# A change to a kernel

A Trainium2 kernel in raw Bass. Each change is traced through the code before it is run; then its result is given, and at the end why.

## The inputs

From the reference program:

~~~python
D_MODEL = 1024
BATCH = 1
SEQ = 512
DEPTH = 1
DEC_BATCH = 8
DEC_SEQ = 8
PAST_LEN = 4096
PAGE_SIZE = 128
HEAD_DIM = 64
N_HEADS_A = 8
WIDTH_A = N_HEADS_A * HEAD_DIM
MOBA_BLOCK = 256
MOBA_TOPK = 3
Q_CHUNK = 128
N_HEADS_B = 8
WIDTH_B = N_HEADS_B * HEAD_DIM
D_DECAY_LORA = 64
D_AAA_LORA = 64
D_GATE_LORA = 128
RWKV_PROJ = 3 * WIDTH_B + D_DECAY_LORA + D_AAA_LORA + D_GATE_LORA
PROJ_W = 3 * WIDTH_A + RWKV_PROJ + 2 * D_MODEL
D_FF = 2816
CONV_W = 3
RMS_EPS = 1e-6
GN_EPS = 64e-5
SPLIT_IN = (WIDTH_A, 2 * WIDTH_A, 3 * WIDTH_A, 3 * WIDTH_A + RWKV_PROJ)
SPLIT_B = (WIDTH_B, 2 * WIDTH_B, 3 * WIDTH_B, 3 * WIDTH_B + D_DECAY_LORA, 3 * WIDTH_B + D_DECAY_LORA + D_AAA_LORA)
kernel_name = 'hybrid_moba_rwkv7_convffn_step'
~~~

The reference program's inputs, by name, type and shape:

~~~text
x_prompt: float32 [1, 512, 1024]
x_sample: float32 [8, 8, 1024]
cache_k: float32 [1, 320, 128, 8, 64]
cache_v: float32 [1, 320, 128, 8, 64]
page_table: int32 [8, 32]
state_wkv: float32 [1, 8, 8, 64, 64]
state_tshift: float32 [1, 8, 1792]
state_conv: float32 [1, 8, 2, 5632]
ln1_g: float32 [1, 1024]
w_in: float32 [1, 1024, 5376]
w_br_a: float32 [1, 512, 1024]
mu: float32 [1, 1792]
w0: float32 [1, 512]
w2: float32 [1, 64, 512]
a0: float32 [1, 512]
a2: float32 [1, 64, 512]
g2: float32 [1, 128, 512]
k_k: float32 [1, 512]
k_a: float32 [1, 512]
r_k: float32 [1, 8, 64]
lnx_g: float32 [1, 512]
lnx_b: float32 [1, 512]
w_br_b: float32 [1, 512, 1024]
w_o: float32 [1, 1024, 1024]
ln2_g: float32 [1, 1024]
w_up: float32 [1, 1024, 5632]
conv_w: float32 [1, 3, 5632]
conv_b: float32 [1, 5632]
w_down: float32 [1, 2816, 1024]
lnf_g: float32 [1024]
~~~

## The kernel

This version passes the check below. Parts that the changes do not touch are left out, as marked.

~~~python
from contextlib import ExitStack
import numpy as np
import concourse.bass as bass
from concourse import mybir
F32 = mybir.dt.float32
F32R = mybir.dt.float32r
I32 = mybir.dt.int32
ALU = mybir.AluOpType
ACT = mybir.ActivationFunctionType
AX = mybir.AxisListType
P = 128
D = 1024
# ... lines 13 to 20 left out
WA = 512
NPB = 1792 // P
NG = D // P
DFF = 2816
NF = DFF // P
# ... lines 26 to 29 left out
NBLK = PAST // BLK
PAIRS = DB // 2
PER = NBLK + 1
STEPS = PAIRS * PER
FILLS = PAIRS * NBLK
RING = 3
# ... lines 36 to 44 left out
C = 64
# ... lines 46 to 59 left out
W_DOWN = W_UP + 2 * NF
KH = NF // 2
# ... lines 62 to 129 left out
def fill_step(f):
    return PER * (f // NBLK) + 1 + f % NBLK
def step_fill(i):
    return NBLK * (i // PER) + i % PER - 1
def slot_of(f):
    return f % RING
def nth_fill(f):
    return f // RING + 1
# ... lines 138 to 160 left out
def layout():
# ... lines 162 to 164 left out
    for i in range(STEPS):
        for part in range(4):
            now += ((5, 2)[i % PER == 0], 0, (12, 4)[i % PER == 0] + (12, 3)[(i + 1) % PER == 0], 0)[part]
            for _ in range(1 + part % 2):
                k = a // 3 % 4 + 1
                if part % 2 and a < 3 * UNITS and (i, part) not in unit_at and unit_free <= now + 5 and 48 * a <= 3 * UNITS * (i + 1):
                    if (i, part) in chunk_at:
# ... lines 172 to 175 left out
                    unit_at[i, part] = a
# ... lines 177 to 179 left out
                elif n < STAGES and (i, part) not in chunk_at and chunk_free <= now + (5 if last_unit is None else 8) and now + weight_of(n)[0] / 2 <= 40 + 16.5 * (4 * i + part + 1):
# ... lines 181 to 185 left out
                    chunk_at[i, part] = n
# ... lines 187 to 190 left out
LAST_UNIT = max(i for i, part in UNIT_AT)
SAMPLE_END = max(i for (i, part), n in CHUNK_AT.items() if n < SAMPLE_POS * CHUNK_STAGES + SAMPLE_STAGES)
LAST_CHUNK = max(i for i, part in CHUNK_AT)
def fill_behind(i):
    return next(f for f in range(FILLS) if fill_step(f) - RING >= i)
EARLY_T = (NCH - 1) * C
LATE_T = T - EARLY_T
EARLY_AT = {(max(i for (i, part), n in CHUNK_AT.items() if n < SAMPLE_POS * CHUNK_STAGES) + 1 + k, 2): k for k in range(10)}
# ... lines 199 to 210 left out
def build(nc, xin, kvcache, pages, s0t, sshift, sconv, pvec, consts, lora, w_in, w_br, w_o, w_up, w_down,
          yT, kT_out, v_out, vs_out, wkvp, tsh_out, conv_out, wkvs):
    ctx = ExitStack()
    with ctx:
# ... lines 215 to 236 left out
        wh = [split_view(a, KT, P) for i, a in enumerate((42368, 43392, 10368))]
# ... lines 238 to 245 left out
        wuh = [split_view(13312 + 1024 * i, KT, P) for i in range(2)]
        hhl = split_view(18176, NF, T)
        WD_AT = (15360, 9216, 10624, 12032)
        wdh = [split_view(a, KH, P) for a in (16768, 37760, 39168, 40576)]
        wdl = [split_view(a, KH, P) for a in WD_AT]
# ... lines 251 to 253 left out
        def sems(name, n):
            return [sem(f"{name}{i}") for i in range(n)]
# ... lines 256 to 258 left out
        wr = [view(9216 + 1024 * i, KT, P) for i in range(4)]
        kvring = [view(a, 4, 2 * WA) for a in (17920, 4608, 8704)]
# ... lines 261 to 271 left out
        vp = view(2304, 4, WA)
        vsm = view(42368, WA)
# ... lines 274 to 300 left out
        lo = take(2 * WA)
        w2a2, g2 = lo[:, 0:WA], lo[:, WA:2 * WA]
# ... lines 303 to 320 left out
        hh = view(18176, NF, T)
        wd = [view(a, KH, P) for a in WD_AT]
        cu = [view(30848 + 608 * i, 608) for i in range(4)]
        cc = [view(33280 + 592 * i, 592) for i in range(4)]
        scv = view(35648, 2 * NF, DB * 2)
# ... lines 326 to 328 left out
        assert spare[3] + T <= BASE - 2 * NF * 18
        assert spare[8] + T <= at_pv and spare[10] + T <= at_tsh and spare[13] + T <= at_rs
        EARLY = len(spare)
        hhh = [split_view(a, T) for a in spare + [4608 + T * i for i in range(NF - EARLY)]]
# ... lines 333 to 336 left out
        cvo = view(BASE - 2 * NF * 18, 2 * NF, 18)
        ident, ones, bones, causal = (cst[:, CV[n]:CV[n] + P] for n in ("ident", "ones", "bones", "causal"))
        geps = cst[:, CV["geps"]:CV["geps"] + 1]
        spread = cst[:, CV["spread"]:CV["spread"] + P]
        reset = cst[:, CV["reset"]:CV["reset"] + T]
        cmp1 = view(places[5], NBLK, NBLK)
        cmp2 = cst[:, CV["reset"] + 240:CV["reset"] + 496].rearrange("p (a b) -> p a b", a=NBLK)
        stat = cst[:, CV["reset"]:CV["reset"] + 24 * 9 + 8]
        gsum = [stat[:, 24 * i:24 * i + NBLK] for i in range(2)]
        low = [stat[:, 24 * i:24 * i + PER] for i in range(2, 4)]
        esum = [stat[:, 24 * i:24 * i + PER] for i in range(4, 6)]
        bm, mb, wt = (stat[:, 24 * i:24 * i + PER] for i in range(6, 9))
        sc = stat[:, 216:224]
        tri = cst[:, CV["tri"]:CV["tri"] + 256].rearrange("p (a b) -> p a b", a=16)
        colm = cst[:, CV["colm"]:CV["colm"] + 512].rearrange("p (a b) -> p a b", a=DB)
        rowm = cst[:, CV["rowm"]:CV["rowm"] + DB]
        def mpair(name, at=0):
            a = CV[name] + at
            return cst[:, a:a + 128].rearrange("p (a o b) -> p a o b", a=2, o=1).to_broadcast([P, 2, HP, C])
        def mone(name, at=0):
            a = CV[name] + at
            return cst[:, a:a + 64].rearrange("p (o b) -> p o b", o=1).to_broadcast([P, HP, C])
        def pcol(name, i):
            if isinstance(i, int):
                return pv[:, PV[name] + i:PV[name] + i + 1]
            return pv[:, bass.ds(i + PV[name], 1)]
        def tile_of(w, i):
            if isinstance(i, int):
                return w[i]
            return w[bass.ds(i, 1)].rearrange("o p k n -> p (o k) n")
        def row_of(a, k):
            return a[k] if type(a) is list else a[:, k, :]
        def pair(b):
            return ps[:, 2 * b:2 * b + 2, 0:HALF]
        def lin(a):
            return a.rearrange("p (h n) -> p h n", h=2)
        def lin3(a):
            return a.rearrange("p o (h n) -> p (o h) n", h=2)
        def q4(bank, j=0):
            return ps[:, bank, 256 * j:256 * j + 256].rearrange("p (a b) -> p a b", a=HP)
        def q8(bank):
            return ps[:, bank, :].rearrange("p (c a b) -> p c a b", c=2, a=HP)
        def two_banks():
            return ps[:, 0:2, 0:2 * C].rearrange("p b (a n) -> p b a n", a=2)
        def by_bank(a):
            return a.rearrange("p (a b) n -> p b a n", b=2)
        def late(bank):
            return ps[:, bank, 0:HP * LATE_T].rearrange("p (a n) -> p a n", a=HP)
        def cols_of(c):
            return slice(SEQ, T) if c is None else slice(c * C, (c + 1) * C)
        def heads():
            for hp in range(HP):
                for half in range(2):
# ... lines 390 to 397 stand in the diff
        sq_ready, sq_used, ms_ready, rt_ready, xn_ready = (sem(n) for n in ("sq_ready", "sq_used", "ms_ready", "rt_ready", "xn_ready"))
        sq_sum = sem("sq_sum")
        p_tile, qk_out, v_tile, v_evac, u_ready, xm_done, tsh_done, qks_done, rs_ready, rs_turned = (sem(n) for n in (
            "p_tile", "qk_out", "v_tile", "v_evac", "u_ready", "xm_done", "tsh_done", "qks_done", "rs_ready", "rs_turned"))
        own = {n: sem("own_" + n) for n in ("shift", "attn", "prep", "chunk0", "loop", "gn", "dense", "norm", "chunk", "acc")}
        pr_rc, pr_sp, pr_kk = sem("kk_inverse"), sem("kk_spread"), sem("kk_normed")
        at_lg, at_mx, at_ex, at_pn, at_tp, at_tc, at_pv, at_oe = (sem(n) for n in (
            "at_logits", "at_max", "at_exp", "at_norm", "at_transposed", "at_pt", "at_pv", "at_out"))
        pr_sq, pr_ss, pr_mx, pr_rt, pr_r, pr_lin, pr_w, pr_sig, pr_exc, pr_exp, pr_b, pr_bp, pr_done = (sem(n) for n in (
            "kk_sq", "kk_ss", "kk_ms", "kk_rt", "r_decayed", "lora_act", "lora_mm", "lora_sig", "excl", "decays", "bonus_in", "bonus_mm", "prep_done"))
        ch_g, ch_ev, ch_amt, ch_x, ch_xe, ch_d, ch_te, ch_w, ch_we, ch_u, ch_ue, ch_y, ch_ye, ch_s, st_ready = (sem(n) for n in (
            "c_gram", "c_gram_out", "c_levels", "c_x", "c_x_out", "c_d", "c_t", "c_w", "c_w_out", "c_u", "c_u_out",
            "c_y", "c_y_out", "c_s", "state_ready"))
        ss_ex, ss_w, ss_we, ss_u, ss_ue, ss_y, ss_s, ss_st = (sem(n) for n in (
            "ss_exp", "ss_w", "ss_w_out", "ss_u", "ss_u_out", "ss_y", "ss_s", "ss_state"))
        sa_q, sa_lg, sa_lo, sa_gs, sa_ex, sa_tp, sa_tc, sa_pv, sa_oe, sa_m, sa_w, sa_ob, sa_ot, sa_oo = (sem(n) for n in (
            "s_q", "s_logits", "s_lowest", "s_gate_sum", "s_exp", "s_transposed", "s_pt", "s_pv", "s_o_out", "s_least", "s_weights",
            "s_o", "s_ot", "s_oa"))
        gn_mm, gn_dev, gn_sq, gn_rt, gn_nm, gn_aff, gn_out, yb_hi = (sem(n) for n in (
            "gn_mm", "gn_deviation", "gn_sq", "gn_rt", "gn_normed", "gn_affine", "gn_out", "yb_hi"))
        ga_mm, m_done, ga_sig, gn_rc = sem("gate_mm"), sem("m_done"), sem("gate_sigmoid"), sem("gn_inverse")
        ga_free = sems("gate_free", 4)
        o_mm, h_done = sem("o_mm"), sem("h_done")
        up_mm, up_ev, up_st, up_c0, up_cv, up_si, up_h, up_cp, up_z = (sem(n) for n in (
            "up_mm", "up_u", "up_state", "up_c0", "up_cv", "up_silu", "up_h", "up_conv_out", "up_zero"))
        dn_mm, y_done = sem("down_mm"), sem("y_done")
        stored = sem("stored")
        k_stored, ws_stored = sem("k_stored"), sem("wkvs_stored")
        N_STORES = 8
        block = ctx.enter_context(nc.Block())
        @block.sync
        def _(e):
            def w_tile(n):
                if n in (4, 5, 6, 7):
                    e.wait_ge(v_tile, 5 * (n // 2 - 1))
                elif n >= 8:
                    e.wait_ge(p_tile, n - 7)
                e.dma_start(wr[n % 4], w_in[IN_ORDER[n]]).then_inc(w_a[n % 4], 16)
            e.dma_start(pv[:, :], pvec).then_inc(s_pv, 16)
            for i in range(4):
                e.dma_start(x0[:, 2 * i:2 * i + 2, :], xin[:, 2 * i:2 * i + 2, :]).then_inc(s_x[i], 16)
                if i < 2:
                    w_tile(i)
            e.dma_start(cst[:, 0:256], consts[:, 0:256]).then_inc(s_c0, 16)
            w_tile(2)
            w_tile(3)
            e.dma_start(cst[:, 256:NCV], consts[:, 256:NCV]).then_inc(s_c1, 16)
            e.dma_start(shs[:, :, :], sshift).then_inc(s_c1, 16)
            e.dma_start(lo[:, :], lora).then_inc(s_c1, 16)
            e.dma_start(ptab[:, :], pages).then_inc(s_c1, 16)
            for n in range(NV, 14):
                w_tile(n)
            e.wait_ge(v_evac, 10)
            e.dma_start(v_out, vp[:, :, :]).then_inc(stored, 16)
            e.dma_start(vs_out, vsm[0:NS, :]).then_inc(stored, 16)
            for n in range(14, NV + NR + NQ):
                w_tile(n)
            e.wait_ge(tsh_done, NPB)
            e.dma_start(tsh_out, tsh[:, :, :]).then_inc(stored, 16)
            e.wait_ge(s_c1, 64)
            def fill(f):
                p, j = f // NBLK, f % NBLK
# ... lines 460 to 473 stand in the diff
                    e.wait_ge(k_stored, 16)
                    e.wait_ge(stored, 48)
                    e.dma_start(s0[:, :, :, :].rearrange("p a b c -> p (a b c)"), s0t).then_inc(s_s0, 16)
                elif f == STATES_OUT:
                    e.wait_ge(ss_st, HP)
                    e.dma_start(wkvs, s0[:, :, :, :].rearrange("p a b c -> p (a b c)")).then_inc(ws_stored, 16)
                elif f == X_IN:
                    e.wait_ge(ws_stored, 16)
                    e.dma_start(x[:, :, :], xin).then_inc(s_x[0], 16)
                elif f == GATES_IN:
                    e.wait_ge(st_ready, NCH + 1)
                    e.dma_start(wkvp, st[:, :, :].rearrange("p a b -> p (a b)")).then_inc(st_stored, 16)
                    for s in range(2):
                        e.dma_start(wrg[s], w_in[26 + 8 * s]).then_inc(w_g[s], 16)
                    e.dma_start(wrg[2], w_br[0]).then_inc(w_g[2], 16)
                fill(f)
                if f == 2:
                    e.wait_ge(qk_out, 2 * HP)
                    e.dma_start(kT_out, kf[:, :, :]).then_inc(k_stored, 16)
            for c in range(1, NG):
                for s in range(2):
                    e.wait_ge(ga_mm, gate_products(c - 1, s))
                    e.dma_start(wrg[s], w_in[c + (26 + 8 * s)]).then_inc(w_g[s], 16)
                if c > 1:
                    e.wait_ge(ga_mm, gate_products(c - 2, 2))
                e.dma_start(wrg[2 + c % 2], w_br[c]).then_inc(w_a[3] if c % 2 else w_g[2], 16)
            for i in range(KT):
                if i < 4:
                    e.wait_ge(ga_mm, gate_products(*((NG - 1, 0), (NG - 1, 1), (NG - 2, 2), (NG - 1, 2))[i]))
                elif i >= 4:
                    e.wait_ge(o_mm, i - 3)
                e.dma_start(wrg[i % 4], w_o[i]).then_inc(w_a[i % 4], 16)
            def up_tiles(it):
                for s in range(4):
                    if it == 0:
# ... lines 509 to 515 stand in the diff
            for it in range(1, NF // 2):
                up_tiles(it)
            for i, (c, h) in enumerate(HALVES):
                if 1 <= i < 4:
# ... lines 520 to 526 stand in the diff
                e.wait_ge(xn_ready, 2 * (i + 1))
                e.dma_start(yT[:, 2 * i:2 * i + 2, :], xn[:, 2 * i:2 * i + 2, :]).then_inc(stored, 16)
            e.wait_ge(k_stored, 16)
            e.wait_ge(ws_stored, 16)
            e.wait_ge(st_stored, 16)
            e.wait_ge(stored, 16 * N_STORES)
        @block.tensor
        def _(e):
            def split_product(outs, w, act, start, stop):
                wh_, wl_ = w
                for i, (lhs, rhs) in enumerate(((wh_, act[0]), (wh_, act[1]), (wl_, act[0]))):
                    for out, cols in outs:
                        ins = e.matmul(out, lhs, rhs[:, cols], start=(start and i == 0), stop=(stop and i == 2))
                return ins
            def halves_of(b):
                return [(ps[:, 2 * b + h, 0:HALF], slice(h * HALF, (h + 1) * HALF)) for h in range(2)]
            def padded_of(b):
                return [(ps[:, 2 * b, 0:256], slice(0, 256)), (ps[:, 2 * b + 1, 0:320], slice(256, T))]
            def project(outs, w, act, nk, done, k0=0, start=True, stop=True, a0=0, act_ready=None):
                for k in range(nk):
                    if act_ready is not None:
                        act_ready(a0 + k)
                    i = split_product(outs, (w[0][:, k0 + k, :], w[1][:, k0 + k, :]), (row_of(act[0], a0 + k), row_of(act[1], a0 + k)),
                                      start and k == 0, stop and k == nk - 1)
                i.then_inc(done, 1)
            def xn_split(n):
                def ready(k):
                    e.wait_ge((xs_even, xs_odd)[k % 2], n * (KT // 2) + k // 2 + 1)
                return ready
            halves = [slice(0, 64), slice(64, 128)]
            xs = (xh, xl)
            xs1 = (xh1, xl)
            def square_sums(n):
                e.wait_ge(sq_sum, 6 * (n + 1))
                e.wait_ge(sq_ready, (n + 1) * KT)
                for src, first in ((sqa[n], True), (sqs[n][1], False)):
                    for h in range(2):
                        i = e.matmul(ps[:, 6 + h, 0:HALF], ones, src[:, h * HALF:(h + 1) * HALF], start=first, stop=not first)
                i.then_inc(sq_used, 1)
            def v_product(j, t4, bank):
                t0 = t4 * P if t4 < 4 else T - P
                for k in range(KT):
                    for n, (a, w) in enumerate(((xh1, wvh), (xh1, wvl), (xl, wvh))):
                        i = e.matmul(ps[:, bank, 0:256], a[:, k, t0:t0 + P], w[j][:, :, k, :],
                                     start=(k == 0 and n == 0), stop=(k == KT - 1 and n == 2))
                i.then_inc(v_tile, 1)
            def first_product():
                e.wait_ge(w_hi, 2)
                for k in range(KT):
                    e.wait_ge(xh_ready, k + 1)
# ... lines 577 to 601 left out
            def lora_part(hp):
# ... lines 603 to 605 left out
                for w in range(2):
                    r = slice(64 * w, 64 * w + 64)
# ... lines 608 to 619 left out
            def key_norm(hp):
# ... lines 621 to 623 left out
                r = slice(32 * hp, 32 * hp + 32)
# ... lines 625 to 667 left out
            def values(u):
                hp, qt = unit_of(u)
                e.wait_ge(at_tc, u + 1)
                for k in range(qt + 1):
                    for h, r in enumerate(halves):
# ... lines 673 to 678 left out
            def gram(n, k):
# ... lines 680 to 692 left out
                for j, (lhs, rhs) in enumerate(ops):
# ... lines 694 to 714 left out
            def chunk_w(c):
                e.wait_ge(st_ready, c + 1)
                sA = AL[:, :, cols_of(c)]
                for a in range(2):
                    cols = slice(a * C, (a + 1) * C)
                    for b in range(2):
                        for r in halves:
                            e.matmul(ps[r, b, cols], sA[r, 2 * a + b, :], st[r, 2 * a + b, :], start=True, stop=False)
                    for b in range(2):
                        for r in halves:
                            i = e.matmul(ps[r, b, cols], mm1[r, 0, 2 * a + b, :], mkv[r, 1, 2 * a + b, :], start=False, stop=True)
# ... lines 726 to 732 left out
            def chunk_y(c):
# ... lines 734 to 742 left out
                for a in range(2):
                    cols = slice(a * C, (a + 1) * C)
                    for b in range(2):
                        for r in halves:
                            e.matmul(ps[r, b, cols], st[r, 2 * a + b, :], sR[r, 2 * a + b, :], start=True, stop=False)
                    state(2 * a)
                    for b in range(2):
                        for r in halves:
                            e.matmul(ps[r, b, cols], uu[r, 2 * a + b, :], mm1[r, 1, 2 * a + b, :], start=False, stop=False)
                    state_end(2 * a)
                    state(2 * a + 1)
                    for b in range(2):
                        for r in halves:
                            i = e.matmul(ps[r, b, cols], mkv[r, 1, 2 * a + b, :], mkv[r, 0, 2 * a + b, :], start=False, stop=True)
# ... lines 757 to 760 left out
            def sample_w(hp):
                if hp == 0:
                    e.wait_ge(s_s0, 16)
                cols = slice(hp * C, (hp + 1) * C)
                e.wait_ge(ss_ex, hp + 1)
                for b in range(DB):
                    for r in halves:
                        e.matmul(ps[r, 1, cols], ex[hp % 2][r, b, :], s0[r, hp, b, :], start=(b == 0), stop=False)
                for r in halves:
                    i = e.matmul(ps[r, 1, cols], mm1[r, 0, hp, :], mkv[r, 1, hp, :], start=False, stop=True)
# ... lines 771 to 775 left out
                    i = e.matmul(ps[r, 0, hp * C:(hp + 1) * C], tt[r, 1, hp, :], ww[r, hp, :], start=True, stop=True)
                i.then_inc(ss_u, 1)
            def sample_y(hp):
                e.wait_ge(ss_ue, 1)
                cols = slice(hp * C, (hp + 1) * C)
                e.wait_ge(ss_ex, HP + hp + 1)
                for b in range(DB):
                    for r in halves:
                        e.matmul(ps[r, 1, cols], s0[r, hp, b, :], ex[hp % 2][r, b, :], start=(b == 0), stop=False)
                for r in halves:
                    e.matmul(ps[r, 1, cols], mkv[r, 1, hp, :], mkv[r, 0, hp, :], start=False, stop=False)
                for r in halves:
                    i = e.matmul(ps[r, 1, cols], uu[r, hp, :], mm1[r, 1, hp, :], start=False, stop=True)
                i.then_inc(ss_y, 1)
            def sample_s(hp):
                exu, exv = (ex[2], ex[3]) if hp % 2 == 0 else (ex[0], ex[1])
                e.wait_ge(ss_ex, 2 * HP + hp + 1)
                if hp >= 2:
                    e.wait_ge(ss_st, hp - 1)
                for r in halves:
                    e.matmul(ps[r, 2 * (hp % 2), :], bk[r, 0, hp, :], exu[r, :, :], start=True, stop=False)
                for r in halves:
                    i = e.matmul(ps[r, 2 * (hp % 2), :], bk[r, 1, hp, :], exv[r, :, :], start=False, stop=True)
                i.then_inc(ss_s, 1)
            def sample_stage(k):
                if k < 4:
                    gram(SAMPLE_POS, k)
                elif k < 8:
                    (level_x, level_d)[k % 2](None, (k - 4) // 2)
                elif k < 12:
                    sample_w(k - 8)
                elif k == 12:
                    sample_u()
                elif k < 17:
                    sample_y(k - 13)
                else:
                    sample_s(k - 17)
            def qk_step(i):
                p, j = i // PER, i % PER
                if i == 0:
                    e.wait_ge(sa_q, 4)
                    e.wait_ge(qks_done, 2)
                else:
                    e.wait_ge(sa_ex, i)
                    e.wait_ge(sa_gs, i)
                if j == 0:
                    for s in range(2):
                        for hp in range(HP):
                            m_ = e.matmul(ps[32 * hp:32 * hp + 32, 7, 0:NS], qbd[:, (2 * p + s) * HP + hp, :], qks[:, HP + hp, :],
# ... lines 825 to 831 stand in the diff
                                          kvring[slot_of(f)][:, 2 * s:2 * s + 2, hp * PAGE:(hp + 1) * PAGE],
                                          start=(s == 0), stop=(s == 1))
                m_.then_inc(sa_lg, 1)
            def turn_step(i):
                e.wait_ge(sa_ex, i + 1)
                if i:
                    e.wait_ge(sa_tc, i)
                if i % PER == 0:
                    t_ = e.transpose(ps[0:NS, 5, 0:P], pe_[i % 2][:, 0:NS], ident)
                else:
                    for q in range(2):
                        t_ = e.transpose(ps[:, 5, q * P:(q + 1) * P], pe_[i % 2][:, q * P:(q + 1) * P], ident)
                t_.then_inc(sa_tp, 1)
            def pv_step(i):
                e.wait_ge(sa_tc, i + 1)
                if i:
                    e.wait_ge(sa_oe, i)
                if i > PER and i % PER == 12:
                    e.wait_ge(sa_oo, i // PER + 1)
                if i % PER == 0:
                    for s in range(2):
                        for hp in range(HP):
                            m_ = e.matmul(ps[32 * hp:32 * hp + 32, 6, 0:P], pT[i % 2][0:NS, 2 * s, 32 * hp:32 * hp + 32],
# ... lines 855 to 860 stand in the diff
                                          kvring[slot_of(f)][:, k, WA + hp * P:WA + (hp + 1) * P], start=(k == 0), stop=(k == 3))
                m_.then_inc(sa_pv, 1)
            def out_turn(p):
                e.wait_ge(sa_ob, p + 1)
                e.wait_ge(sa_oe, min(STEPS, PER * (p + 1) + 12))
                e.transpose(ps[:, 6, 0:P], acc[0], ident).then_inc(sa_ot, 1)
            def chunk_stage(n):
                if n is None:
                    return
                c, k = stage_of(n)
                if c is None:
                    sample_stage(k)
                elif k < 4:
                    gram(number(c), k)
                elif k < 14:
                    (level_x, level_d)[k % 2](c, (k - 4) // 2)
                else:
                    (chunk_w, chunk_u, chunk_y)[k - 14](c)
            def early_sums(hp, w, act):
                e.matmul(ps[:, 3 + hp % 2, 0:EARLY_T], w, act[:, 0:EARLY_T], start=True, stop=True).then_inc(gn_mm, 1)
            def early_norm(k):
                pair_ = range(2 * (k % 2), 2 * (k % 2) + 2)
                if k < 2:
                    e.wait_ge(ch_ye, NCH - 1)
                    e.wait_ge(at_oe, UNITS)
                    for hp in pair_:
                        if k:
                            e.wait_ge(gn_dev, hp - 1)
                        early_sums(hp, bones, R[:, hp, :])
                elif k == 3:
                    e.wait_ge(gn_sq, HP)
                    for hp in range(HP):
                        i = e.matmul(ps[32 * hp:32 * hp + 32, 3, 0:EARLY_T], bones[:, 48:80], dsq[:, hp, 0:EARLY_T], start=True, stop=True)
                    i.then_inc(gn_mm, 1)
                elif k in (6, 7):
                    e.wait_ge(gn_rc, 2)
                    for hp in pair_:
                        if k == 7:
                            e.wait_ge(gn_nm, hp - 1)
                        r = slice(32 * hp, 32 * hp + 32)
                        early_sums(hp, spread[r, :], knr[r, :])
                elif k in (8, 9):
                    for hp in pair_:
                        if k == 8:
                            e.wait_ge(gn_nm, hp + 3)
                        else:
                            e.wait_ge(gn_out, hp - 1)
                        early_sums(hp, g2[:, hp * P:(hp + 1) * P], gd)
            def late_norm(k):
# ... lines 910 to 922 left out
                elif k == 4:
                    e.wait_ge(gn_rc, 3)
                    for hp in range(HP):
                        r = slice(32 * hp, 32 * hp + 32)
# ... lines 927 to 932 left out
            def end_work(i, part):
                if (i, part) in EARLY_AT:
                    early_norm(EARLY_AT[i, part])
                if (i, part) in LATE_AT:
                    late_norm(LATE_AT[i, part])
                if (i, part) in GATE_AT:
                    gate_part(0, *GATE_AT[i, part])
# ... lines 940 to 998 left out
            for q in range(2 * NF):
# ... lines 1000 to 1007 left out
                project(padded_of(s), (wuh[s % 2], wl[s]), xs, KT, up_mm, act_ready=xn_split(2) if q == 0 else None)
# ... lines 1009 to 1011 left out
            for i, (c, h) in enumerate(HALVES):
                e.wait_ge(w_lo, W_DOWN + i + 1)
                if h == 0:
                    if c < 3:
                        e.wait_ge(up_ev, 2 * NF - 3 + c)
                    else:
                        e.wait_ge(y_done, c - 2)
                project(halves_of(c % 3), (wdh[i % 4], wdl[i % 4]), (hhh, hhl), KH, dn_mm, start=(h == 0), stop=(h == 1),
                        a0=KH * h, act_ready=(lambda k: e.wait_ge(hh_lo, k + 1)) if c == 0 else None)
            e.wait_ge(up_ev, 2 * NF)
            square_sums(2)
        @block.scalar
        def _(e):
# ... lines 1025 to 1031 left out
            def w_split(hi, raw, arrived, n):
                e.wait_ge(arrived, n)
                e.activation(hi[:, :, :], raw, ACT.Copy).then_inc(w_hi, 1)
            def w_next(n):
                hi = wvh[n // 2][:, n % 2] if n < NV else wh1[n % 2]
                w_split(hi, wr[n % 4], w_a[n % 4], 16 * (n // 4 + 1))
# ... lines 1038 to 1052 left out
            def lora_out(hp):
                for w, (dst, name) in enumerate(((AL, "w0"), (BE, "a0"))):
# ... lines 1055 to 1113 left out
            def o_out(i):
                if i >= OPS:
                    e.wait_ge(own["acc"], i - OPS + 1)
                e.wait_ge(sa_pv, i + 1)
# ... lines 1118 to 1121 left out
            def pt_out(i):
                e.wait_ge(sa_tp, i + 1)
                if i >= 2:
                    e.wait_ge(sa_pv, i - 1)
                if i % PER == 0:
                    for s in range(2):
                        mine = slice(16 * s, 16 * s + 16)
# ... lines 1129 to 1172 left out
            def end_work(i, part):
                if (i, part) in EARLY_AT:
                    early_norm(EARLY_AT[i, part])
                if (i, part) in LATE_AT:
                    late_norm(LATE_AT[i, part])
                if part == 2 and LAST_CHUNK < i <= LAST_CHUNK + KT // 2:
# ... lines 1179 to 1182 left out
                if part == 2 and i in (STEPS - 5, STEPS - 4):
# ... lines 1184 to 1186 left out
                    w_split(wh[s], wrg[s], w_g[s], 16)
                if (i, part) == (STEPS - 3, 2):
                    e.wait_ge(sa_pv, STEPS - 2)
                    e.activation(oah[:, :, 0:SEQ], oa[:, :, 0:SEQ], ACT.Copy).then_inc(oa_hi, 1)
                if (i, part) == (STEPS - 2, 2):
                    e.wait_ge(sa_pv, STEPS - 1)
                    e.wait_ge(gn_out, HP + 1)
                    for hp in range(HP):
                        e.activation(ybh[:, hp, :], yb[:, hp, :], ACT.Copy).then_inc(yb_hi, 1)
                if (i, part) == (STEPS - 1, 0):
                    w_split(wh[2], wrg[2], w_g[2], 16)
            exp_step(0)
            for i in range(STEPS):
                pt_out(i)
                attention(UNIT_AT.get((i - 1, 3)))
                chunk_copies(CHUNK_AT.get((i, 0)))
                end_work(i, 0)
                chunk_copies(CHUNK_AT.get((i, 1)))
                attention(UNIT_AT.get((i, 1)))
                o_out(i)
                if i + 1 < STEPS:
                    exp_step(i + 1)
                chunk_copies(CHUNK_AT.get((i, 2)))
                end_work(i, 2)
                chunk_copies(CHUNK_AT.get((i, 3)))
                if i > PER and i % PER == 2:
                    weights(i // PER - 1)
            w_split(wh[0], wrg[0], w_g[0], 32)
            weights(PAIRS - 1)
            def gate_sigmoid(c, s):
                e.wait_ge(ga_free[s], c + 1)
                e.activation(gt[c % 2][s], gt[c % 2][s], ACT.Sigmoid).then_inc(ga_sig, 1)
            for c in range(NG):
                for s in range(2):
                    gate_sigmoid(c, s)
                    if c + 1 < NG and c + s:
                        w_split(wh[s], wrg[s], w_g[s], 16 * (c + 2))
                if c == 0:
                    e.wait_ge(sa_ot, PAIRS)
                    e.wait_ge(st_stored, 16)
                if c + 1 < NG:
                    if c % 2:
                        w_split(wbh[0], wrg[2], w_g[2], 8 * (c + 3))
                    else:
                        w_split(wbh[1], wrg[3], w_a[3], 8 * (c + 14))
            def h_out(c):
                e.wait_ge(h_done, c + 1)
                e.activation(xh[:, c, :], x[:, c, :], ACT.Copy, scale=pcol("ln2", c)).then_inc(xh_ready, 1)
                square_part(1, c)
            for i in range(KT):
                if i < 3:
                    e.wait_ge(ga_mm, gate_products(*((NG - 1, 0), (NG - 1, 1), (NG - 2, 2))[i]))
                else:
                    e.wait_ge(o_mm, i - 2)
# ... lines 1241 to 1250 stand in the diff
                e.wait_ge(up_h, j + 1)
                e.activation(hhh[j], hh[:, j, :], ACT.Copy).then_inc(hh_hi, 1)
            for q in range(2 * NF):
                s, j = q % 4, q // 2
                col = j + NF * (q % 2)
                e.wait_ge(up_ev, q + 1)
                e.wait_ge(up_st, q + 1)
                if q >= 4:
                    e.wait_ge(up_h, j - 1)
# ... lines 1260 to 1268 stand in the diff
                elif 1 <= j <= EARLY:
                    hh_split(j - 1)
            for j in range(EARLY, NF):
# ... lines 1272 to 1278 stand in the diff
                    square_part(2, c)
            root(2)
        @block.gpsimd
        def _(e):
            def w_split(n, lo, raw, hi):
                e.wait_ge(w_hi, n + 1)
                e.tensor_tensor(lo[:, :, :], raw, hi[:, :, :], ALU.subtract).then_inc(w_lo, 1)
            def w_next(n):
                if n < NV:
                    w_split(n, wvl[n // 2][:, n % 2], wr[n % 4], wvh[n // 2][:, n % 2])
                else:
                    w_split(n, wl[n % 4], wr[n % 4], wh1[n % 2])
            def square_sum(n, k):
                e.wait_ge(sq_ready, n * KT + k + 1)
                if k > 1:
                    e.wait_ge(sq_sum, 6 * n + k - 1)
                e.tensor_tensor(sqa[n], sqa[n], sqs[n][k % 2], ALU.add).then_inc(sq_sum, 1)
            def last_rows(m_):
                e.wait_ge(u_ready, m_ + 1)
                e.tensor_copy(tsh[:, IN_ORDER[NV + m_] - 12, :], ub[m_ % 2][:, 512:593].rearrange("p (b n) -> p b n", n=9)[:, :, 0]).then_inc(tsh_done, 1)
            def decayed(hp):
                up_to = tmp[4 * (hp % 2) + 2]
                e.wait_ge(pr_b, hp + 1)
                e.wait_ge(pr_exp, 2 * hp + 2)
                e.tensor_copy(lc[:, hp, 0:8], up_to[:, 0:SEQ].rearrange("p (c n) -> p c n", n=C)[:, :, C - 1])
                e.tensor_copy(lc[:, hp, 8:16], up_to[:, SEQ:T].rearrange("p (c n) -> p c n", n=DT)[:, :, DT - 1])
                e.tensor_tensor(R[:, hp, :], R[:, hp, :], up_to, ALU.mult).then_inc(pr_r, 1)
            for n in range(6):
                w_next(n)
            for m_ in range(NR + NQ):
                if m_ < NR:
                    last_rows(m_)
                if m_ + 2 < NR + NQ:
                    w_next(NV + m_ + 2)
                if m_ in (15, 17, 19):
                    decayed((m_ - 15) // 2)
                elif m_ == 18:
                    e.wait_ge(qk_out, HP)
                    e.tensor_copy(qks[:, 0:HP, :], qf[:, :, SEQ:T]).then_inc(qks_done, 1)
            e.wait_ge(qk_out, 2 * HP)
            e.tensor_copy(qks[:, HP:2 * HP, :], kf[:, :, SEQ:T]).then_inc(qks_done, 1)
            decayed(HP - 1)
            def stage(n):
                e.wait_ge(ch_ev, n * 5 + 1)
                if n:
                    e.wait_ge(ch_x, products(chunk_of(n)))
                for l in range(LEVELS - 1):
                    i = e.tensor_tensor(amt[:, l, :, :], aa[:, 1, :, :], mone("lvl", 128 + 64 * l), ALU.mult)
                i.then_inc(ch_amt, 1)
            for n in range(NCH + 1):
                stage(n)
            for n in range(3 * NG):
                c, s = n // 3, n % 3
                if s < 2:
                    w_split(W_GATE + n, wlg[s], wrg[s], wh[s])
                else:
                    w_split(W_GATE + n, wlg[2 + c % 2], wrg[2 + c % 2], wbh[c % 2])
            for i in range(KT):
                w_split(W_OUT + i, wlg[i % 4], wrg[i % 4], wh[i % 3])
                if i >= 4:
                    square_sum(1, i - 3)
            w_split(W_UP, wl[0], wr[0], wuh[0])
            square_sum(1, KT - 3)
            square_sum(1, KT - 2)
            w_split(W_UP + 1, wl[1], wr[1], wuh[1])
# ... lines 1344 to 1348 left out
            for q in range(2 * NF):
                s, j = q % 4, q // 2
                col = j + NF * (q % 2)
# ... lines 1352 to 1359 left out
                if n < 2 * NF:
                    w_split(W_UP + n, wl[n % 4], wr[n % 4], wuh[n % 2])
                else:
                    w_split(W_UP + n, wdl[n - 2 * NF], wd[n - 2 * NF], wdh[n - 2 * NF])
            for i in range(2, 2 * KT + 4):
                if i < 2 * KT:
                    w_split(W_DOWN + i, wdl[i % 4], wd[i % 4], wdh[i % 4])
# ... lines 1367 to 1369 left out
        def _(e):
# ... lines 1371 to 1409 left out
            for j in range(2):
                cols = slice(256 * j, 256 * j + 256)
                for t4 in range(5):
                    bank = ((0, 1, 2, 3, 4), (6, 7, 0, 1, 2))[j][t4]
                    e.wait_ge(v_tile, 5 * j + t4 + 1)
                    if t4 < 4:
                        e.tensor_scalar(vp[:, t4, cols], ps[:, bank, 0:256], rsc[:, t4:t4 + 1], None, ALU.mult).then_inc(v_evac, 1)
                    else:
# ... lines 1418 to 1420 left out
                        e.tensor_copy(vsm[0:NS, cols], d).then_inc(v_evac, 1)
# ... lines 1422 to 1483 left out
            for m_ in range(NR + NQ):
# ... lines 1485 to 1516 left out
                if m_ == 19:
                    e.wait_ge(qks_done, 1)
                    for half in range(2):
                        r = slice(64 * half, 64 * half + 64)
# ... lines 1521 to 1611 left out
            def low_step(i):
                p, j = i // PER, i % PER
                e.wait_ge(sa_lg, i + 1)
# ... lines 1615 to 1672 left out
            def o_rows(p):
                e.wait_ge(sa_ot, p + 1)
                for half in range(2):
                    r = slice(64 * half, 64 * half + 64)
# ... lines 1677 to 1731 left out
            def early_norm(k):
# ... lines 1733 to 1738 left out
                elif k in (4, 5):
                    e.wait_ge(gn_rt, 1)
                    cols = slice((k - 4) * (EARLY_T // 2), (k - 3) * (EARLY_T // 2))
                    e.reciprocal(knr[:, cols], knr[:, cols]).then_inc(gn_rc, 1)
# ... lines 1743 to 1770 left out
            def end_work(i, part):
                if (i, part) in EARLY_AT:
                    early_norm(EARLY_AT[i, part])
                if (i, part) in LATE_AT:
                    late_norm(LATE_AT[i, part])
                if part == 2 and LAST_CHUNK < i <= LAST_CHUNK + KT // 2:
# ... lines 1777 to 1782 left out
                if (i, part) == (STEPS - 2, 0):
                    e.wait_ge(oa_hi, 1)
                    e.tensor_tensor(oal[:, :, 0:SEQ], oa[:, :, 0:SEQ], oah[:, :, 0:SEQ], ALU.subtract).then_inc(oa_split, 1)
                if (i, part) == (STEPS - 1, 0):
# ... lines 1787 to 1789 left out
                if (i, part) == (STEPS - 1, 2):
                    e.wait_ge(sa_pv, STEPS - 1)
# ... lines 1792 to 1873 left out
            def taps(q):
                s, j = q % 4, q // 2
                col = j + NF * (q % 2)
# ... lines 1877 to 1893 left out
            for q in range(2 * NF):
# ... lines 1895 to 1900 left out
            gated(NF - 1)
            for j in range(EARLY, NF):
# ... lines 1903 to 1908 left out
_ARGS = ["xin", "kvcache", "pages", "s0t", "sshift", "sconv", "pvec", "consts", "lora", "w_in", "w_br", "w_o", "w_up", "w_down"]
_OUTS = [("yT", (P, KT, T)), ("kT", (P, HP, T)), ("v", (P, 4, WA)), ("vs", (NS, WA)), ("wkvp", (P, HP * HD)),
         ("tsh", (P, NPB, 9)), ("conv", (P, 2 * NF, 18)), ("wkvs", (P, HP * DB * HD))]
def kernel(**inputs):
# ... lines 1913 to 1915 left out
    def tiles(w, nk, cols=None):
        w = w if cols is None else w[:, cols[0]:cols[1]]
# ... lines 1918 to 1923 left out
    d = {
        "xin": xt.T.reshape(KT, P, T).transpose(1, 0, 2),
        "kvcache": np.concatenate([a["cache_k"][0].transpose(0, 2, 3, 1).reshape(npool, HP, P, PAGE).transpose(0, 2, 1, 3)
                                   .reshape(npool, P, WA), a["cache_v"][0].reshape(npool, PAGE, WA)], axis=2),
# ... lines 1928 to 1930 left out
        "sconv": a["state_conv"][0].transpose(2, 0, 1).reshape(2 * NF, P, DB * 2).transpose(1, 0, 2),
# ... lines 1932 to 1935 left out
        "w_in": tiles(a["w_in"][0], KT),
        "w_br": np.concatenate([tiles(a["w_br_a"][0], HP), tiles(a["w_br_b"][0], HP)], axis=2),
        "w_o": tiles(a["w_o"][0], KT),
        "w_up": tiles(a["w_up"][0], KT),
        "w_down": tiles(a["w_down"][0], NF),
# ... lines 1941 to 1953 left out
    k = o["kT"].transpose(2, 1, 0).reshape(T, WA)
    v = o["v"].transpose(1, 0, 2).reshape(SEQ, WA)
# ... lines 1956 to 1965 left out
~~~

## The check

Each version is built for the chip and then run in the instruction-level simulator with its race detector on. The run must end, and the outputs must be finite and agree with the reference within bounds. A version can fail by a data race, a semaphore race, a deadlock, NaN or inf, wrong values, a read of memory that it has not written, or a refusal by the build. The simulator fills memory that was never written with NaN and refuses most reads of bytes that still belong to an earlier tile. The race detector takes semaphore waits and drains, with what follows from them, as order. Queue order serves between TensorE's matmuls and transposes, except in the row-tile case below; on another engine it does not order a compute instruction's write after an earlier compute instruction's read, whatever the distance. It also counts as data races, when nothing orders them, two engines on one PSUM bank and 32-partition quadrant, reads included; two matmuls from different row tiles of one tiling mode into one bank and quadrant; and two Pool instructions in which different Q7 cores both read or both write the same 16 partitions, the cores being counted from each operand's start partition. A wait on an engine's compute instruction covers its earlier compute instructions. Most reads of SBUF or PSUM bytes last written under another tensor's name are refused, padding included.

## Change 1, to the kernel above

~~~diff
--- before.py
+++ after.py
@@ -390,8 +390,8 @@
                     yield hp, slice(64 * half, 64 * half + 64)
         s_c0, s_c1, s_pv, s_s0 = (sem(n) for n in ("ones_in", "const_in", "params_in", "states_in"))
         s_x = sems("x_in", 4)
-        kv_fill = sems("kv_fill", RING)
-        w_a, w_g, w_u, w_d = sems("w_in", 4), sems("w_gate", 3), sems("w_up", 4), sems("w_down", 4)
+        k_fill, v_fill = sems("k_fill", RING), sems("v_fill", RING)
+        w_a, w_g, w_ud = sems("w_in", 4), sems("w_gate", 3), sems("w_up_down", 4)
         w_hi, w_lo, xh_ready, xs_even, xs_odd, hh_hi, hh_lo, yb_split, oa_split, st_stored = (sem(n) for n in (
             "w_hi", "w_lo", "xn_hi", "xn_lo_even", "xn_lo_odd", "hh_hi", "hh_lo", "yb_split", "oa_split", "state_stored"))
         oa_hi = sem("oa_hi")
@@ -460,14 +460,16 @@
                 found = [nc.values_load_multi_w_load_instructions(
                     ptab[0:1, (2 * p + s) * NPG + 2 * j:(2 * p + s) * NPG + 2 * j + 2], engines=(mybir.EngineType.SP,),
                     min_val=0, max_val=kvcache.shape[0] - 1)[1] for s in range(2)]
-                if f >= RING:
-                    e.wait_ge(sa_pv, fill_step(f - RING) + 1)
-                elif f == 0:
+                if f == 0:
                     e.wait_ge(p_tile, NR + NQ)
-                for s in range(2):
-                    for a, pg in enumerate(found[s]):
-                        e.dma_start(kvring[slot_of(f)][:, 2 * s + a, :],
-                                    kvcache[bass.ds(pg, 1)].rearrange("o p n -> p (o n)")).then_inc(kv_fill[slot_of(f)], 16)
+                for part, filled in ((0, k_fill), (1, v_fill)):
+                    if f >= RING:
+                        e.wait_ge((sa_lg, sa_pv)[part], fill_step(f - RING) + 1)
+                    cols = slice(part * WA, (part + 1) * WA)
+                    for s in range(2):
+                        for a, pg in enumerate(found[s]):
+                            e.dma_start(kvring[slot_of(f)][:, 2 * s + a, cols],
+                                        kvcache[bass.ds(pg, 1)].rearrange("o p n -> p (o n)")[:, cols]).then_inc(filled[slot_of(f)], 16)
             for f in range(FILLS):
                 if f == STATES_IN:
                     e.wait_ge(at_oe, UNITS)
@@ -509,7 +511,7 @@
                         e.wait_ge(o_mm, (1, 6, 6, 1)[s])
                     else:
                         e.wait_ge(up_mm, it * 4 + (s - 3))
-                    e.dma_start(wr[s], tile_of(w_up, it * 2 + (s // 2 + NF * (s % 2)))).then_inc(w_u[s], 16)
+                    e.dma_start(wr[s], tile_of(w_up, it * 2 + (s // 2 + NF * (s % 2)))).then_inc(w_ud[s], 16)
             up_tiles(0)
             e.wait_ge(o_mm, KT)
             e.dma_start(scv[:, :, :], sconv).then_inc(s_s0, 16)
@@ -520,7 +522,7 @@
                     e.wait_ge(up_mm, 2 * NF - 3 + i)
                 elif i >= 4:
                     e.wait_ge(dn_mm, i - 3)
-                e.dma_start(wd[i % 4], w_down[c][:, h * KH:(h + 1) * KH, :]).then_inc(w_d[i % 4], 16)
+                e.dma_start(wd[i % 4], w_down[c][:, h * KH:(h + 1) * KH, :]).then_inc(w_ud[i % 4], 16)
             e.wait_ge(up_cp, 2 * NF)
             e.dma_start(conv_out, cvo[:, :, :]).then_inc(stored, 16)
             for i in range(4):
@@ -825,7 +827,7 @@
                                           start=(s == 0), stop=(s == 1))
                 else:
                     f = step_fill(i)
-                    e.wait_ge(kv_fill[slot_of(f)], 64 * nth_fill(f))
+                    e.wait_ge(k_fill[slot_of(f)], 64 * nth_fill(f))
                     for s in range(2):
                         for hp in range(HP):
                             m_ = e.matmul(ps[32 * hp:32 * hp + 32, 7, 0:BLK], qbd[:, (2 * p + s) * HP + hp, :],
@@ -855,6 +857,7 @@
                                           vsm[0:NS, hp * P:(hp + 1) * P], start=(s == 0), stop=(s == 1))
                 else:
                     f = step_fill(i)
+                    e.wait_ge(v_fill[slot_of(f)], 64 * nth_fill(f))
                     for k in range(4):
                         for hp in range(HP):
                             m_ = e.matmul(ps[32 * hp:32 * hp + 32, 6, 0:P], pT[i % 2][:, k, 32 * hp:32 * hp + 32],
@@ -1241,10 +1244,10 @@
                 w_split(wh[i % 3], wrg[i % 4], w_a[i % 4], 16 * (i // 4 + 1 + (7, 7, 6, 10)[i % 4]))
                 if i >= 3:
                     h_out(i - 3)
-            w_split(wuh[0], wr[0], w_u[0], 16)
+            w_split(wuh[0], wr[0], w_ud[0], 16)
             h_out(KT - 3)
             h_out(KT - 2)
-            w_split(wuh[1], wr[1], w_u[1], 16)
+            w_split(wuh[1], wr[1], w_ud[1], 16)
             h_out(KT - 1)
             root(1)
             def hh_split(j):
@@ -1260,9 +1263,9 @@
                 e.activation(cc[s], cu[s][:, 2:594], ACT.Identity, bias=pcol("cb", col), scale=pcol("cw2", col)).then_inc(up_c0, 1)
                 n = q + 2
                 if n < 2 * NF:
-                    w_split(wuh[n % 2], wr[n % 4], w_u[n % 4], 16 * (n // 4 + 1))
+                    w_split(wuh[n % 2], wr[n % 4], w_ud[n % 4], 16 * (n // 4 + 1))
                 else:
-                    w_split(wdh[n - 2 * NF], wd[n - 2 * NF], w_d[n - 2 * NF], 16)
+                    w_split(wdh[n - 2 * NF], wd[n - 2 * NF], w_ud[n - 2 * NF], 8 * NF + 16)
                 if q % 2:
                     e.wait_ge(up_cv, q + 1)
                     e.activation(cc[s], cc[s], ACT.Silu).then_inc(up_si, 1)
@@ -1272,7 +1275,7 @@
                 hh_split(j)
             for i in range(2, 2 * KT + 4):
                 if i < 2 * KT:
-                    w_split(wdh[i % 4], wd[i % 4], w_d[i % 4], 16 * (i // 4 + 1))
+                    w_split(wdh[i % 4], wd[i % 4], w_ud[i % 4], 8 * NF + 16 * (i // 4 + 1))
                 if i >= 4 and HALVES[i - 4][1]:
                     c = HALVES[i - 4][0]
                     e.wait_ge(y_done, c + 1)
~~~

### Trace

1. The hunks in order.
 - Semaphores: `kv_fill` (3) becomes `k_fill` and `v_fill` (3 each). `w_u` and `w_d` (4 each) become `w_ud` (4).
 - `fill(f)` on SP: each page is loaded in two column halves. The K half waits on `sa_lg`, the V half on `sa_pv`.
 - `up_tiles`: increments `w_ud[s]` instead of `w_u[s]`.
 - The w_down load loop: increments `w_ud[i % 4]` instead of `w_d[i % 4]`.
 - `qk_step`: waits `k_fill`. `pv_step`: gains a wait on `v_fill`.
 - ScalarE: the waits for the up tiles now use `w_ud`. The waits for the down tiles use `w_ud` with the base `8 * NF`.

2. Semaphore count and DMA operands. The count moves by +3 and -4, so it falls by one. With `cols` = 0:512 or 512:1024, the destination `kvring[slot][:, 2 * s + a, cols]` is [128, 512]. The source `kvcache[...].rearrange("o p n -> p (o n)")[:, cols]` is also [128, 512], in 2 KiB runs. Shapes match, and the last dimension is contiguous. `found` is computed once and used for both halves in the same call.

3. Do the halves match the readers? `qk_step` reads `hp * PAGE:(hp + 1) * PAGE` for hp 0..3, which is columns 0 to 511. `pv_step` reads `WA + hp * P`, which is columns 512 to 1023. K readers see only K bytes and V readers only V bytes, so each wait covers what its matmul reads.

4. Counts of the fills. Each fill makes four DMAs per half, each adding 16, so 64 per fill and half. Fill 0 goes to slot 0 with target 64. Fill 3 goes to slot 0 with target 128. Fill 63 goes to slot 0 with nth_fill 22 and target 1408. Both waits ask for the full total.

5. Reuse of a slot. Fill 3's K half waits `sa_lg >= fill_step(0) + 1` = 2, that is, the `qk_step(1)` matmuls that read slot 0's K. Those were issued after their own `k_fill` wait for 64, so fill 3's increments cannot meet that wait. Fill 3's V half waits `sa_pv >= 2`, that is, `pv_step(1)`, which now waits `v_fill` 64 first. A middle fill, f = 32, has fill_step(29) = 17*1+1+13 = 31 and waits for 32 on both. Both halves are ordered, write after read and increment after wait.

6. Could the SP queue block? K(f) needs `sa_lg` of a step three fills back, which is an earlier event than the `sa_pv` that used to be awaited. V(f) waits exactly what the old code waited for both halves. No new cycle appears: `pv_step` of fill f waits V(f), which depends only on `pv_step` of fill f-3. After each fill SP has still observed the same `sa_pv` value as formerly, so later SP loads lose no order.

7. Arithmetic of `w_ud`. NF = 22, so `up_tiles(it)` runs for it = 0..10. Each slot gets 11 increments of 16, which is 176 = 8 * NF. The first down tile in a slot should then bring 192 = `8 * NF + 16`, and tile i = 15 should bring 176 + 16 * 4 = 240. The targets are right as sums.

8. Can a wait on `w_ud` be met by different increments? Among the up tiles: tile n + 4 in slot s is loaded after `e.wait_ge(up_mm, it * 4 + (s - 3))`. For tile 4 that is up_mm >= 1, so product 0 is complete. Product 0 uses `wuh[0]`, which ScalarE made after its wait `w_ud[0] >= 16`. The next increment is ordered after that wait. For tile 40 SP waits up_mm >= 37, so product 36 is done and tile 36's wait (160) has passed. This part closes.

9. The boundary between up tiles and down tiles. The down loop reads:
 `if 1 <= i < 4: e.wait_ge(up_mm, 2 * NF - 3 + i)`, `elif i >= 4: e.wait_ge(dn_mm, i - 3)`, then `dma_start(wd[i % 4], ...).then_inc(w_ud[i % 4], 16)`.
 For i = 1 the wait is up_mm >= 42, so product 41 is done and tile 41's wait in slot 1 has passed. For i = 2 it is 43 and for i = 3 it is 44, which cover tiles 42 and 43. For i >= 4, `dn_mm` covers the previous down half in the slot. For i = 0 neither branch applies, so the DMA has no wait of its own. The memory allows it: `WD_AT[0]` = 15360 lies past `wr` (9216 to 13312) and `wuh` (13312 to 15360).

10. What orders wd[0]'s increment against ScalarE's wait for tile 40? SP's last wait before it is in `up_tiles(10)`, s = 3: 40 + 0 = 40, so product 39 is done. Tile 40 was issued on SP three DMAs earlier, after up_mm >= 37. ScalarE awaits it in its loop at q = 38, n = 40: `w_split(wuh[0], wr[0], w_ud[0], 16 * (40 // 4 + 1))`, that is `w_ud[0] >= 176`, after `e.wait_ge(up_ev, 39)`.
 Product 39 needs the split of tile 39, which ScalarE makes at q = 37, one iteration before that wait. Tile 40's split goes into `wuh[0]`, which product 38 reads, and product 40 is its consumer. So up_mm reaching 40 does not depend on ScalarE having passed the wait for tile 40.
 PE's waits in lines 1000 to 1007 are left out. For the printed operands, product 39 needs only tile 39's `wuh[1]` and `wl[3]` and a free bank pair; nothing there calls for tile 40.

11. Values at that point. `w_ud[0]` is 160 with tile 40 and wd[0] both possibly in flight, each adding 16 in up to 16 engine increments. Does issue order on SP help? The Trainium skill's DMA page says completion is not FIFO per issuing engine, and that two DMAs in flight sharing one semaphore can let the lower target pass before the first has landed. So 176 can be reached with wd[0]'s increments while part of `wr[0]` is still stale. Formerly `w_u[0]` and `w_d[0]` were separate, so the same early issue was harmless. This suspicion does not close.

12. The remaining place is the first down wait, `w_ud[0] >= 192` at q = 42, which needs both DMAs and is complete. Slots 1 to 3 are ordered by step 9.

13. Weighing. The ring split is consistent in counts, bytes and order. The merged semaphore is faulty at one place: the increment of the first w_down tile on `w_ud[0]` is not ordered with the wait `w_ud[0] >= 176` for up tile 40. The missing order is in the program, so a detector that follows waits should meet it on any schedule. A stale read of `wr[0]` would be its consequence and ranks behind. The forecast is a semaphore race on `w_ud[0]`.

Verdict before the run: it fails with a semaphore race (chance of passing: 7 in 100).

### Result

The version failed with a semaphore race.

~~~text
SemaphoreRace: SP (I-5393) increments semaphore 121:w_up_down0 from 176 to 192 and is not ordered after Activation (I-18342)'s wait for it >= 176, which can be met by SP (I-5386) (incremented it to 176) and also by this update: on hardware the wait may pass after either.
~~~

## Trying a fix

Step 10 found it: on `w_ud[0]`, I-5386 is tile 40's load reaching 176, I-5393 the `wd[0]` load reaching 192, and I-18342 ScalarE's wait for 176. The repair must hold back `wd[0]`'s load until product 40, the first printed proof that this wait passed, is done.

~~~diff
--- before.py
+++ after.py
@@ -519,5 +519,5 @@
                 up_tiles(it)
             for i, (c, h) in enumerate(HALVES):
-                if 1 <= i < 4:
+                if i < 4:
                     e.wait_ge(up_mm, 2 * NF - 3 + i)
                 elif i >= 4:
~~~

For i = 0 SP now waits `up_mm >= 41`. Product 40 needs tile 40's split, which follows ScalarE's wait for 176, so the increment to 192 is ordered. Tiles 40 to 43 are already issued, and ScalarE wants 192 only at q = 42, so no cycle is visible. Slots 1 to 3 already use this pattern. The remaining risk is a second fault in the `k_fill` and `v_fill` split, whose waits look consistent. Chance of passing: 92 in 100.

The patched version passed the check.

The run confirms the order on `w_ud[0]` and the ring split; the patched version was not run on a chip. The patch cures the fault and keeps the whole change. It gives up `wd[0]`'s load running beside product 40.

"must hold back" and "the first printed proof" are too strong: ScalarE's `w_hi` increment for tile 40 follows its wait and precedes product 40, so `w_hi` >= W_UP + 41 would also serve.

## Why change 1 failed

A DMA's increment that a wait did not count races when it is ordered neither after that wait nor after the DMA increments that the wait counted. The race detector reports this from the program's order. Here SP issues `wd[0]`'s load after waiting neither for ScalarE's wait nor for tile 40's data to land.

On a chip the values could come out wrong (not run): the Trainium skill's DMA page says that, with two in-flight DMAs sharing a semaphore, a wait can pass before the first has fully landed.

The trace in hindsight. The forecast was right, and by the true cause. Step 10 decided it, with step 9's unguarded i = 0. Step 6's "depends only on `pv_step` of fill f-3" is too narrow: V(f) also follows SP's earlier waits in its queue. Of these only the K halves' waits on `sa_lg` are new, and each is met before the `sa_pv` wait of the same count. Step 10's "needs only" leaves out the activations `xs`, which every up product reads; tile 40 has no part in them.

Steps 8, 9 and 10 and the patch itself rely on PE's left-out waits between the splits and the products; the pass of the patched version agrees with them. The stale read of `wr[0]` in step 11 was not reported; the patched version closes the way to it, since `wd[0]` is now issued after ScalarE's wait for tile 40. The ring split of steps 3 to 6 and the merged `w_ud` are both kept in the patched version.

To carry over. When two load streams are merged onto one semaphore, check for each wait that every increment it does not count is ordered after that wait, or after the increments it counts. The first DMA of the second stream on each semaphore is a place to look; right sums are not enough.
